# A change to a kernel

A Trainium2 kernel in Tile. Each change is traced through the code before it is run; then its result is given, and at the end why.

## The inputs

From the reference program:

~~~python
D_MODEL = 2048
BATCH = 1
SEQ = 256
DEPTH = 2
N_A_LAYERS = DEPTH // 2
N_B_LAYERS = DEPTH - N_A_LAYERS
MEM_LEN = 256
MEM_HEADS = 4
MEM_HEAD_DIM = 128
MEM_WIDTH = MEM_HEADS * MEM_HEAD_DIM
MIX_WIDTH = D_MODEL
POOL_WIDTH = MIX_WIDTH - MEM_WIDTH
POOL_WINDOWS = (2, 4, 8, 16)
N_POOL_GROUPS = len(POOL_WINDOWS)
POOL_GROUP = POOL_WIDTH // N_POOL_GROUPS
DIFF_HEAD_DIM = 64
DIFF_V_DIM = 2 * DIFF_HEAD_DIM
DIFF_HEADS = POOL_WIDTH // DIFF_V_DIM
DIFF_QK_WIDTH = DIFF_HEADS * DIFF_HEAD_DIM
DIFF_V_WIDTH = DIFF_HEADS * DIFF_V_DIM
KV_WIDTH = 2 * DIFF_QK_WIDTH + DIFF_V_WIDTH
ROPE_THETA = 500000.0
ROPE_DIM = DIFF_HEAD_DIM // 4
D_FF = 4 * D_MODEL
Q_BLOCK = 128
EPS = 1e-6
NEG_INF = -1e30
kernel_name = 'yoco_pool_diffattn_memory_hybrid'
_drawn_inputs = setup_inputs
def setup_inputs(seed: int = 0) -> dict:
    key = jax.random.key(seed)
    ks = jax.random.split(key, 20)
    f32 = jnp.float32
    def nrm(k, shape, scale):
        return jax.random.normal(k, shape, f32) * scale
    def gain(k, shape, noise=0.02):
        return 1.0 + noise * jax.random.normal(k, shape, f32)
    return {
        'x': nrm(ks[0], (BATCH, SEQ, D_MODEL), 1.0),
        'mem': nrm(ks[1], (BATCH, MEM_LEN, D_MODEL), 1.0),
        'mix_norm': gain(ks[2], (DEPTH, D_MODEL)),
        'w_in': nrm(ks[3], (DEPTH, D_MODEL, MIX_WIDTH), D_MODEL ** -0.5),
        'w_out': nrm(ks[4], (DEPTH, MIX_WIDTH, D_MODEL), 0.5 * MIX_WIDTH ** -0.5),
        'mem_norm': gain(ks[5], (DEPTH, D_MODEL)),
        'w_mem_kv': nrm(ks[6], (DEPTH, D_MODEL, 2 * MEM_WIDTH), D_MODEL ** -0.5),
        'mem_q_norm': gain(ks[7], (DEPTH, MEM_HEAD_DIM)),
        'mem_k_norm': gain(ks[8], (DEPTH, MEM_HEAD_DIM)),
        'ffn_norm': gain(ks[9], (DEPTH, D_MODEL)),
        'w_ff1': nrm(ks[10], (DEPTH, D_MODEL, D_FF), D_MODEL ** -0.5),
        'w_ff2': nrm(ks[11], (DEPTH, D_FF, D_MODEL), 0.5 * D_FF ** -0.5),
        'pool_w': nrm(ks[12], (N_A_LAYERS, N_POOL_GROUPS, POOL_GROUP, POOL_GROUP), POOL_GROUP ** -0.5),
        'pool_scale': gain(ks[13], (N_A_LAYERS, POOL_WIDTH), 0.1),
        'kv_norm': gain(ks[14], (D_MODEL,)),
        'w_kv': nrm(ks[15], (D_MODEL, KV_WIDTH), D_MODEL ** -0.5),
        'k_norm': gain(ks[16], (DIFF_HEAD_DIM,)),
        'q_norm': gain(ks[17], (N_B_LAYERS, DIFF_HEAD_DIM)),
        'diff_lambda': nrm(ks[18], (N_B_LAYERS, 4, DIFF_HEAD_DIM), 0.1),
        'subln_norm': gain(ks[19], (N_B_LAYERS, DIFF_V_DIM)),
    }
def setup_inputs(seed=0):
    import zlib
    import numpy as np
    out = dict(_drawn_inputs(seed))
    spreads = {}
    factors = {'mix_norm': 6.318,
     'mem_norm': 8.0,
     'mem_q_norm': 8.0,
     'mem_k_norm': 8.0,
     'ffn_norm': 3.539,
     'kv_norm': 8.0,
     'k_norm': 8.0,
     'q_norm': 8.0,
     'subln_norm': 8.0}
    for name, (base, spread) in spreads.items():
        noise = np.random.default_rng([zlib.crc32(name.encode()), seed]).standard_normal(out[name].shape)
        drawn = base * np.exp(spread * noise) if base else spread * noise
        out[name] = __import__('jax').numpy.asarray(drawn.astype(out[name].dtype))
    for name, factor in factors.items():
        out[name] = (out[name] * factor).astype(out[name].dtype)
    return out
~~~

## The kernel

This version passes the check below. Parts that the changes do not touch are left out, as marked.

~~~python
import math
from contextlib import ExitStack
import numpy as np
import concourse.bass as bass
import concourse.tile as tile
from concourse import mybir
from concourse._compat import with_exitstack
F32 = mybir.dt.float32
F32R = mybir.dt.float32r
BF16 = mybir.dt.bfloat16
AF = mybir.ActivationFunctionType
ALU = mybir.AluOpType
AX = mybir.AxisListType
PSUM = bass.MemoryType.PSUM
P = 128
T = 256
NK = 16
HEADS = 12
EPS = 1e-6
LAM_INIT = 0.8 - 0.6 * math.exp(-0.3)
NH = 725
NBLK = 5796
# ... lines 23 to 32 stand in the diff
    def __init__(self, nc, wst, wpool):
        self.nc, self.wst, self.wpool = nc, wst, wpool
        self.order = []
        self.pos = 0
        self.loaded = 0
        self.raw = {}
        self.split = {}
        self.done = 0
    def load(self, upto):
        while self.loaded < min(upto, NH):
# ... lines 43 to 49 stand in the diff
        nq = NBLK // 4
        while self.done < min(q + 1 + self.AHEAD, nq):
            i = self.done
            self.load(i // 2 + 3)
            src = self.raw[i // 2][:, (i % 2) * 512 : (i % 2) * 512 + 512]
            hi = self.wpool.tile([P, 512], F32R, tag="hi", bufs=5, name=f"hi{i}")
            lo = self.wpool.tile([P, 512], F32R, tag="lo", bufs=5, name=f"lo{i}")
            self.nc.scalar.copy(hi, src)
            self.nc.vector.tensor_sub(lo, src, hi.bitcast(F32))
            self.split[i] = (hi, lo)
            if i % 2:
                del self.raw[i // 2]
            self.done += 1
    def block(self, what):
        q, j = divmod(self.pos, 4)
        self.fill(q)
        self.order.append(what)
        self.pos += 1
        hi, lo = self.split[q]
        s = slice(j * P, j * P + P)
        if j == 3:
            del self.split[q]
        return hi[:, s], lo[:, s]
    def wide(self, what):
        q, j = divmod(self.pos, 4)
        assert j == 0
        self.fill(q)
        self.order.append(what)
# ... lines 78 to 84 stand in the diff
    wp = ctx.enter_context(tc.tile_pool(name="wp", bufs=1))
    tp = ctx.enter_context(tc.tile_pool(name="tp", bufs=1))
    pp = ctx.enter_context(tc.tile_pool(name="pp", bufs=1, space=PSUM))
    nc.scalar.preload_act_table_set("natural_log_exp_and_others")
    feed = Feed(nc, wst, wp)
    pend = {}
    now = [0]
    def at(d, fn):
        pend.setdefault(now[0] + d, []).append(fn)
    def tick():
        now[0] += 1
        for fn in pend.pop(now[0], []):
            fn()
# ... lines 98 to 104 stand in the diff
    def stt(out, a, s, b, op0, op1, **kw):
# ... lines 106 to 118 stand in the diff
    ones_b = cp.tile([P, P], F32, name="ones_b")
    eps = cp.tile([P, 1], F32, name="eps")
    lnc = cp.tile([P, 1], F32, name="lnc")
    nc.vector.memset(ones_d, 1.0 / 2048)
    nc.vector.memset(eps, EPS)
    nc.vector.memset(lnc, LNC)
    nc.gpsimd.memset(ones_h, 1.0 / 128)
    nc.gpsimd.memset(ones_b, 0.0)
    nc.gpsimd.memset(ones_b[0:64, 0:64], 1.0 / 64)
    nc.gpsimd.memset(ones_b[64:128, 64:128], 1.0 / 64)
    def gcol(c):
        return param[:, c : c + 1]
    def rsqrt(out, mean):
        l = vt("rs_l")
        nc.scalar.activation(l, mean, AF.Ln, bias=eps)
        h = vt("rs_h")
        nc.scalar.activation(h, l, AF.Exp, bias=lnc, scale=-0.5)
        t = vt("rs_t")
        nc.scalar.activation(t, h, AF.Square)
# ... lines 138 to 143 stand in the diff
        nc.scalar.activation(dst[:, 0:T], src, AF.Copy, scale=g)
        stt(dst[:, T : 2 * T], src, g, dst[:, 0:T].bitcast(F32), ALU.mult, ALU.subtract)
    def split_plain(dst, src):
        nc.scalar.copy(dst[:, 0:T], src)
        nc.vector.tensor_sub(dst[:, T : 2 * T], src, dst[:, 0:T].bitcast(F32))
    def a_part(ps, w, l, n, ks, xs, first=True, last=True):
        for i, k in enumerate(ks):
            hi, lo = feed.block((w, l, k, n, 1))
            nc.tensor.matmul(ps, hi, xs[:, k, :], start=first and i == 0, stop=False)
            nc.tensor.matmul(
                ps[:, T : 2 * T], lo, xs[:, k, 0:T], start=False, stop=last and i == len(ks) - 1
            )
            if feed.pos % 4 == 0:
                tick()
    def c_tile(ps, w, l, n, ks, xs):
        for i, k in enumerate(ks):
            hi, lo = feed.block((w, l, k, n, 1))
            nc.tensor.matmul(ps[:, 0:T], hi, xs[:, k, 0:T], start=i == 0, stop=False)
            nc.tensor.matmul(ps[:, 0:T], hi, xs[:, k, T : 2 * T], start=False, stop=False)
# ... lines 163 to 187 stand in the diff
    def columns(name, bc):
        t = pp.tile([P, 512], F32, tag="t", bufs=1, name="tc_" + name)
        for i in range(2):
# ... lines 191 to 222 stand in the diff
        def turn():
            t4 = pp.tile([P, 2, T], F32, tag="t", bufs=1, name="mt")
            for mb in range(2):
                for t in range(2):
                    nc.tensor.transpose(
                        t4[:, mb, t * P : t * P + P], e[:, t, mb * P : mb * P + P], ident
                    )
            nc.scalar.copy(pT, t4)
        def pv():
            o = pp.tile([P, T], F32, tag="o", bufs=1, name="mo")
            for mb in range(2):
# ... lines 234 to 260 stand in the diff
        def up(q):
            z = sp.tile([P, NK, 512], F32R, tag=sz[q % 2], name=f"z{l}_{q}")
            zs[q] = z
            for i in range(NK):
# ... lines 265 to 279 stand in the diff
            for n in range(NK):
                ps = mmt("ff2")
                for i in range(NK):
                    hi, lo = feed.block(("w_ff2", l, q * NK + i, n, 1))
                    nc.tensor.matmul(ps, hi, z[:, i, :], start=i == 0, stop=False)
                    nc.tensor.matmul(
                        ps[:, T : 2 * T], lo, z[:, i, 0:T], start=False, stop=i == NK - 1
                    )
                    if feed.pos % 4 == 0:
                        tick()
                resid_add(ps, n)
                if done:
                    done(n)
# ... lines 293 to 300 left out
    big = sp.tile([P, 6144], F32, tag="big", name="big0")
# ... lines 302 to 306 left out
    mk = big[:, 3264:4288].rearrange("p (h t) -> p h t", h=4)
    ebuf = [
        big[:, 4288 + i * 512 : 4800 + i * 512].rearrange("p (a t) -> p a t", a=2) for i in range(2)
    ]
    pTb = big[:, 5312:5824].rearrange("p (a t) -> p a t", a=2)
    for u in ups:
# ... lines 313 to 376 stand in the diff
        up = ups[g % 2]
# ... lines 378 to 384 stand in the diff
            d = 1 << s
            lo = 2 * d - 1
            nxt = sbs[s % 2]
            nc.vector.tensor_add(nxt[:, :, lo:], cur[:, :, lo:], cur[:, :, lo - d : 272 - d])
            cur = nxt
        res = sbs[(g + 1) % 2][:, :, 16:]
        stt(res, cur[:, :, 16:], 1.0 / w, up[:, :, 16:], ALU.mult, ALU.subtract)
        inv = const[:, C_INV : C_INV + w].unsqueeze(1).to_broadcast([P, 3, w])
        nc.vector.tensor_mul(res[:, :, 0:w], cur[:, :, 16 : 16 + w], inv)
# ... lines 394 to 402 stand in the diff
                nc.tensor.matmul(ps[:, 0:T], hi, x_i[:, 0:T], start=i == 0, stop=False)
                nc.tensor.matmul(ps[:, 0:T], hi, x_i[:, T : 2 * T], start=False, stop=False)
# ... lines 405 to 412 stand in the diff
    group_u(1)
# ... lines 414 to 428 stand in the diff
    down(lambda n: resid_done(n, [(x_kv, G_KV), (x_mx, G_MIX + 16)]))
    kv = sp.tile([P, 6144], F32, tag="big", name="big1")
    kT = kv[:, 0:3072].rearrange("p (c t) -> p c t", c=12)
    vv = kv[:, 3072:6144].rearrange("p (a d) -> p a d", a=2)
    def rope_tables(g, scale):
        tabs = []
        for i, c in enumerate((C_COS, C_SIN)):
            t = cp.tile([P, T], F32, tag=f"rope{i}", name=f"rope{i}")
            nc.vector.tensor_scalar(
                out=t, in0=const[:, c : c + T], scalar1=gcol(g + i), scalar2=scale,
                op0=ALU.mult, op1=ALU.mult,
            )
# ... lines 441 to 447 stand in the diff
        nc.scalar.activation(sq, raw, AF.Square)
        sh = vt("qk_sh")
        nc.vector.stream_shuffle(sh, raw, swap)
        t1 = vt("qk_t1")
        nc.gpsimd.tensor_mul(t1, raw, tabs[0])
        nc.vector.tensor_mul(sh, sh, tabs[1])
        t3 = vt("qk_t3")
        nc.vector.tensor_add(t3, t1, sh)
        def stats():
            st = stat("st_qk")
            nc.tensor.matmul(st, ones_b, sq, start=True, stop=True)
            y = vt("qk_y")
            rsqrt(y, st)
            nc.vector.tensor_mul(dst, t3, y)
        at(lag, stats)
    mems1 = sp.tile([P, NK, 512], F32R, tag="S0", name="mems1")
    def mem_again(p):
        t = wp.tile([P, 4, T], F32, tag="raw", bufs=3, name="memraw1")
        nc.sync.dma_start(t, memT[:, 4 * p : 4 * p + 4, :])
        for k in range(4):
            at(
                6 + 2 * k,
# ... lines 470 to 491 stand in the diff
    mqg1 = mem_gain(1)
# ... lines 493 to 499 stand in the diff
    for t in range(2):
        nc.scalar.activation(mv1[:, t, :], ps[t], AF.Copy, scale=mem_c[0][:, t : t + 1])
    e1b = [att[:, 2048 + i * 512 : 2560 + i * 512].rearrange("p (m t) -> p m t", m=2) for i in range(2)]
    e0b = [att[:, 3072 + i * 256 : 3328 + i * 256].rearrange("p (m t) -> p m t", m=2) for i in range(2)]
    ab = [att[:, 3584 + i * 384 : 3968 + i * 384] for i in range(2)]
    aTb = [att[:, 4352 + i * 384 : 4736 + i * 384] for i in range(2)]
# ... lines 506 to 533 stand in the diff
            for m, q in enumerate((q1, q2)):
                kk = kT[hh : hh + 64, 6 * m + j, :]
                nc.tensor.matmul(s1[:, m, :], q[hh : hh + 64, P:T], kk, start=True, stop=False)
                nc.tensor.matmul(s1[:, m, P:T], idb, mkb, start=False, stop=True)
            for m, q in enumerate((q1, q2)):
# ... lines 539 to 556 stand in the diff
                stt(dst, e[:, 0, :], zr[:, 2 * i : 2 * i + 1], e[:, 1, :], ALU.mult, ALU.add)
        def turn():
            t3 = pp.tile([P, 384], F32, tag="t", bufs=1, name="dt")
            for i in range(3):
# ... lines 561 to 624 stand in the diff
    c = np.zeros((P, NCST), np.float32)
    c[:, C_ID : C_ID + P] = np.eye(P)
    c[:, C_MASK : C_MASK + P] = np.where(np.arange(P)[None, :] > np.arange(P)[:, None], -1e30, 0.0)
    pos = np.arange(T, dtype=np.float32)
    inv = np.float32(500000.0) ** (-(np.arange(8, dtype=np.float32) * np.float32(2.0)) / np.float32(16.0))
    ang = (pos[:, None] * inv[None, :].astype(np.float32)).astype(np.float32)
    cos, sin = np.cos(ang).T, np.sin(ang).T
# ... lines 632 to 639 left out
def _params(a):
    p = np.zeros((P, NPAR), np.float32)
    for l in range(2):
        p[:, G_MIX + 16 * l : G_MIX + 16 * l + 16] = a["mix_norm"][l].reshape(16, P).T
        p[:, G_MEM + 16 * l : G_MEM + 16 * l + 16] = a["mem_norm"][l].reshape(16, P).T
        p[:, G_FFN + 16 * l : G_FFN + 16 * l + 16] = a["ffn_norm"][l].reshape(16, P).T
        p[:, G_MQ + l] = a["mem_q_norm"][l]
        p[:, G_MK + l] = a["mem_k_norm"][l]
    p[:, G_KV : G_KV + 16] = a["kv_norm"].reshape(16, P).T
    p[:, G_PS : G_PS + 12] = a["pool_scale"][0].reshape(12, P).T
    turn = np.arange(64)
    turn[0:8], turn[8:16] = np.arange(8, 16), np.arange(0, 8)
    for c, g in ((G_QN, a["q_norm"][0]), (G_KN, a["k_norm"])):
        for b in (0, 64):
# ... lines 654 to 660 stand in the diff
    from concourse.bass_utils import run_bass_kernel_spmd as _run
    a = {k: np.asarray(v) for k, v in inputs.items()}
    def chunks(v):
        return np.ascontiguousarray(v.reshape(T, NK, P).transpose(2, 1, 0))
    arrays = {
# ... lines 666 to 671 stand in the diff
    args = [
        nc.dram_tensor(n, v.shape, mybir.dt.from_np(v.dtype), kind="ExternalInput").ap()
        for n, v in arrays.items()
    ]
    args.append(nc.dram_tensor("in_w", (NH, P, 1024), F32, kind="ExternalInput").ap())
    args.append(nc.dram_tensor("out_y", (P, NK, T), F32, kind="ExternalOutput").ap())
    with tile.TileContext(nc) as tc:
        order = trunk(tc, *args)
    w = np.zeros((NH, P, 1024), np.float32)
    mats = {n: a[n] for n in ("w_in", "w_out", "w_mem_kv", "w_ff1", "w_ff2")}
# ... lines 682 to 693 left out
~~~

## The check

Each version is built for the chip and then run in the instruction-level simulator with its race detector on. The run must end, and the outputs must be finite and agree with the reference within bounds. A version can fail by a data race, a semaphore race, a deadlock, NaN or inf, wrong values, a read of memory that it has not written, or a refusal by the build. The simulator fills memory that was never written with NaN and refuses most reads of bytes that still belong to an earlier tile. Tile gives a tile its slot at its first write; tiles of one tag take their slots in the order in which the code first writes them, while other ready work may be reordered; a deadlock over slots is found when the kernel is built. The race detector takes semaphore waits and drains, with what follows from them, as order. Queue order serves between TensorE's matmuls and transposes, except in the row-tile case below; on another engine it does not order a compute instruction's write after an earlier compute instruction's read, whatever the distance. It also counts as data races, when nothing orders them, two engines on one PSUM bank and 32-partition quadrant, reads included; two matmuls from different row tiles of one tiling mode into one bank and quadrant; and two Pool instructions in which different Q7 cores both read or both write the same 16 partitions, the cores being counted from each operand's start partition. A wait on an engine's compute instruction covers its earlier compute instructions. Most reads of SBUF or PSUM bytes last written under another tensor's name are refused, padding included.

## Change 1, to the kernel above

~~~diff
--- before.py
+++ after.py
@@ -23,10 +23,11 @@
 CN = 0.5 ** (1.0 / 3.0)
 LNC = math.log(CN)
 G_MIX, G_MEM, G_FFN, G_KV = 0, 32, 64, 96
-G_PS, G_MQ, G_MK, G_QN, G_KN, G_SUB, G_LAM = 112, 124, 126, 128, 130, 132, 133
-NPAR = G_LAM + 256
+G_PS, G_MQ, G_MK, G_QN, G_KN, G_SUB = 112, 124, 126, 128, 130, 132
+NPAR = 133
 C_ID, C_MASK, C_COS, C_SIN, C_INV = 0, 128, 256, 512, 768
 NCST = 784
+NLAM = 256
 WIN = (2, 4, 8, 16)
 class Feed:
     AHEAD = 4
@@ -43,7 +44,10 @@
             h = self.loaded
             n = min(1024, (NBLK - 8 * h) * P)
             t = self.wpool.tile([P, 1024], F32, tag="raw", bufs=3, name=f"raw{h}")
-            self.nc.sync.dma_start(t[:, :n], self.wst[h, :, :n])
+            step = 512 if h == 0 else 1024
+            for c in range(0, n, step):
+                m = min(step, n - c)
+                self.nc.sync.dma_start(t[:, c : c + m], self.wst[h, :, c : c + m])
             self.raw[h] = t
             self.loaded += 1
     def fill(self, q):
@@ -78,7 +82,7 @@
         self.pos += 4
         return self.split.pop(q)
 @with_exitstack
-def trunk(ctx: ExitStack, tc: tile.TileContext, xT, memT, par, cst, wst, yT):
+def trunk(ctx: ExitStack, tc: tile.TileContext, xT, memT, par, lam, cst, wst, yT):
     nc = tc.nc
     cp = ctx.enter_context(tc.tile_pool(name="cp", bufs=1))
     sp = ctx.enter_context(tc.tile_pool(name="sp", bufs=1))
@@ -98,7 +102,7 @@
     def flush():
         while pend:
             tick()
-    def vt(name, bufs=12):
+    def vt(name, bufs=9):
         return tp.tile([P, T], F32, tag="v", bufs=bufs, name=name)
     def mmt(name):
         return pp.tile([P, 512], F32, tag="mm", bufs=3, name=name)
@@ -106,13 +110,22 @@
         nc.vector.scalar_tensor_tensor(out=out, in0=a, scalar=s, in1=b, op0=op0, op1=op1, **kw)
     param = cp.tile([P, NPAR], F32, name="param")
     const = cp.tile([P, NCST], F32, name="const")
-    nc.gpsimd.dma_start(param, par)
-    memraw = sp.tile([P, 2 * NK, T], F32, tag="S1", name="memraw")
-    for p in range(4):
-        nc.sync.dma_start(memraw[:, 4 * p : 4 * p + 4, :], memT[:, 4 * p : 4 * p + 4, :])
-        feed.load(min(p + 1, 3))
+    lamt = cp.tile([P, NLAM], F32, name="lamt")
+    memraw = sp.tile([P, NK, T], F32, tag="S1", name="memraw")
+    resid = cp.tile([P, NK, T], F32, name="resid")
+    nc.sync.dma_start(param, par)
+    def load_mem(k, n):
+        nc.sync.dma_start(memraw[:, k : k + n, :], memT[:, k : k + n, :])
+    def load_x(k, n):
+        nc.sync.dma_start(resid[:, k : k + n, :], xT[:, k : k + n, :])
+    load_mem(0, 1)
+    feed.load(1)
+    load_mem(1, 2)
+    feed.load(2)
+    load_mem(3, 2)
+    feed.load(3)
     nc.gpsimd.dma_start(const, cst)
-    resid = cp.tile([P, NK, T], F32, name="resid")
+    nc.gpsimd.dma_start(lamt, lam)
     ident = const[:, C_ID : C_ID + P]
     ones_d = cp.tile([P, P], F32, name="ones_d")
     ones_h = cp.tile([P, P], F32, name="ones_h")
@@ -138,6 +151,14 @@
         t2 = vt("rs_t2")
         stt(t2, mean, EPS, t, ALU.add, ALU.mult)
         stt(out, t2, 3.0 * CN * CN, h, ALU.subtract, ALU.mult, reverse0=True)
+    def rsqrt_cols(out, v):
+        n = v.shape[-1]
+        w = [tp.tile([P, 8], F32, tag="w8", bufs=8, name="rc")[:, :n] for _ in range(4)]
+        nc.scalar.activation(w[0], v, AF.Ln)
+        nc.scalar.activation(w[1], w[0], AF.Exp, bias=lnc, scale=-0.5)
+        nc.vector.tensor_mul(w[2], w[1], w[1])
+        nc.vector.tensor_mul(w[3], w[2], v)
+        stt(out, w[3], 3.0 * CN * CN, w[1], ALU.subtract, ALU.mult, reverse0=True)
     def stat(name):
         return pp.tile([P, T], F32, tag="st", bufs=1, name=name)
     def split_gain(dst, src, g):
@@ -163,25 +184,21 @@
             nc.tensor.matmul(ps[:, 0:T], lo, xs[:, k, 0:T], start=False, stop=i == len(ks) - 1)
             if feed.pos % 4 == 0:
                 tick()
+    def wide_step(ps, what, xs, k):
+        hi, lo = feed.wide(what)
+        for t in range(2):
+            xh = xs[:, k, t * P : t * P + P]
+            xl = xs[:, k, T + t * P : T + t * P + P]
+            nc.tensor.matmul(ps[t], xl, hi, start=k == 0, stop=False)
+            nc.tensor.matmul(ps[t], xh, hi, start=False, stop=False)
+            nc.tensor.matmul(ps[t], xh, lo, start=False, stop=k == NK - 1)
+        tick()
     def b_tile(ps, w, l, c, xs):
         for k in range(NK):
-            hi, lo = feed.wide((w, l, k, c, 4))
-            for t in range(2):
-                xh = xs[:, k, t * P : t * P + P]
-                xl = xs[:, k, T + t * P : T + t * P + P]
-                nc.tensor.matmul(ps[t], xh, hi, start=k == 0, stop=False)
-                nc.tensor.matmul(ps[t], xl, hi, start=False, stop=False)
-                nc.tensor.matmul(ps[t], xh, lo, start=False, stop=k == NK - 1)
-            tick()
-    def sum_squares_piece(src, scratch, out):
-        nc.scalar.activation(scratch, src, AF.Square)
-        nc.vector.tensor_reduce(
-            out=out, in_=scratch.rearrange("p k t -> p t k"), axis=AX.X, op=ALU.add
-        )
-    def rstd_from(name, parts):
+            wide_step(ps, (w, l, k, c, 4), xs, k)
+    def rstd_from(name):
         st = stat("st_" + name)
-        for i, a in enumerate(parts):
-            nc.tensor.matmul(st, ones_d, a, start=i == 0, stop=i == len(parts) - 1)
+        nc.tensor.matmul(st, ones_d, acc[name], start=True, stop=True)
         r = cp.tile([P, T], F32, tag="r_" + name, name="r_" + name)
         rsqrt(r, st)
         return r
@@ -191,32 +208,52 @@
             nc.tensor.transpose(t[:, i * P : i * P + P], bc[:, i * P : i * P + P], ident)
         col = cp.tile([P, 2], F32, tag="c_" + name, name="c_" + name)
         nc.vector.tensor_copy(col, t.rearrange("p (a b) -> p a b", b=P)[:, 0:2, 0])
-        return col
-    def mem_norm(src, r, gain, dst):
-        raw = vt("mn_raw")
-        nc.vector.tensor_mul(raw, src, r)
+        col2 = cp.tile([P, 2], F32, tag="d_" + name, name="d_" + name)
+        nc.vector.tensor_mul(col2, col, col)
+        return col, col2
+    def mem_norm(src, r, gain, dst, lag=2):
+        nc.vector.tensor_mul(dst, src, r)
         sq = vt("mn_sq")
-        nc.scalar.activation(sq, raw, AF.Square)
+        nc.scalar.activation(sq, dst, AF.Square)
         def stats():
             st = stat("st_mn")
             nc.tensor.matmul(st, ones_h, sq, start=True, stop=True)
             y = vt("mn_y")
             rsqrt(y, st)
-            stt(dst, raw, gain, y, ALU.mult, ALU.mult)
-        at(2, stats)
-    def mem_head(q, k, v, e, pT, out, lag):
+            stt(dst, dst, gain, y, ALU.mult, ALU.mult)
+        at(lag, stats)
+    def mem_head(src, gq, cols, k, v, e, pT, out):
+        q = tp.tile([P, T], F32, tag="q", bufs=2, name="mq")
+        sq = vt("mq_sq")
+        nc.scalar.activation(q, src, AF.Copy, scale=gq)
+        nc.scalar.activation(sq, src, AF.Square)
+        y = tp.tile([P, 2], F32, tag="m2", bufs=12, name="mq_y")
+        def stats():
+            st = stat("st_mq")
+            for t in range(2):
+                nc.tensor.matmul(
+                    st[:, 2 * t : 2 * t + 2], sq[:, t * P : t * P + P], ones_h[:, 0:2],
+                    start=True, stop=True,
+                )
+            v2 = tp.tile([P, 2], F32, tag="m2", bufs=12, name="mq_v")
+            nc.vector.tensor_mul(v2, st[:, 0:4].rearrange("p (a b) -> p a b", b=2)[:, :, 0], cols[1])
+            nc.vector.tensor_scalar_add(v2, v2, EPS)
+            rsqrt_cols(y, v2)
+            nc.vector.tensor_mul(y, y, cols[0])
         def scores():
             s = pp.tile([P, 2, T], F32, tag="s", bufs=2, name="ms")
             for t in range(2):
                 nc.tensor.matmul(s[:, t, :], q[:, t * P : t * P + P], k, start=True, stop=True)
-            m = tp.tile([P, 2], F32, tag="m2", bufs=4, name="mm_max")
+            m = tp.tile([P, 2], F32, tag="m2", bufs=12, name="mm_max")
             nc.vector.tensor_reduce(out=m, in_=s, axis=AX.X, op=ALU.max, negate=True)
-            z = tp.tile([P, 2], F32, tag="m2", bufs=4, name="mm_sum")
+            nc.vector.tensor_mul(m, m, y)
+            z = tp.tile([P, 2], F32, tag="m2", bufs=12, name="mm_sum")
             for t in range(2):
                 nc.scalar.activation(
-                    e[:, t, :], s[:, t, :], AF.Exp, bias=m[:, t : t + 1], accum_out=z[:, t : t + 1]
+                    e[:, t, :], s[:, t, :], AF.Exp, bias=m[:, t : t + 1], scale=y[:, t : t + 1],
+                    accum_out=z[:, t : t + 1],
                 )
-            zr = tp.tile([P, 2], F32, tag="m2", bufs=4, name="mm_rec")
+            zr = tp.tile([P, 2], F32, tag="m2", bufs=12, name="mm_rec")
             nc.vector.reciprocal(zr, z)
             for t in range(2):
                 nc.vector.tensor_scalar_mul(e[:, t, :], e[:, t, :], zr[:, t : t + 1])
@@ -234,27 +271,33 @@
                 nc.tensor.matmul(o, v(mb), pT[:, mb, :], start=mb == 0, stop=mb == 1)
             nc.scalar.copy(out[:, 0:T], o)
             nc.vector.tensor_sub(out[:, T : 2 * T], o, out[:, 0:T].bitcast(F32))
-        at(lag, scores)
-        at(lag + 2, turn)
-        at(lag + 4, pv)
+        at(1, stats)
+        at(2, scores)
+        at(5, turn)
+        at(6, pv)
     def mem_gain(l):
         g = cp.tile([P, 1], F32, tag=f"mqg{l}", name=f"mqg{l}")
         nc.vector.tensor_scalar_mul(g, gcol(G_MQ + l), 128.0 ** -0.5)
         return g
     acc = {}
+    def add_square(key, src, first, act=False):
+        if first:
+            acc[key] = tp.tile([P, T], F32, tag="acc", bufs=2, name="acc")
+            nc.gpsimd.tensor_mul(acc[key], src, src)
+            return
+        sq = tp.tile([P, T], F32, tag="psq", bufs=3, name="psq")
+        if act:
+            nc.scalar.activation(sq, src, AF.Square)
+        else:
+            nc.gpsimd.tensor_mul(sq, src, src)
+        nc.gpsimd.tensor_add(acc[key], acc[key], sq)
     def resid_add(ps, n):
         nc.vector.tensor_add(resid[:, n, :], resid[:, n, :], ps[:, 0:T])
         nc.vector.tensor_add(resid[:, n, :], resid[:, n, :], ps[:, T : 2 * T])
     def resid_done(n, splits):
         for dst, g in splits:
             split_gain(dst[:, n, :], resid[:, n, :], gcol(g + n))
-        if n == 0:
-            acc[0] = tp.tile([P, T], F32, tag="acc", name="acc")
-            nc.gpsimd.tensor_mul(acc[0], resid[:, n, :], resid[:, n, :])
-        else:
-            sq = tp.tile([P, T], F32, tag="psq", bufs=2, name="psq")
-            nc.gpsimd.tensor_mul(sq, resid[:, n, :], resid[:, n, :])
-            nc.gpsimd.tensor_add(acc[0], acc[0], sq)
+        add_square("x", resid[:, n, :], n == 0)
     def ffn(l, xs, sz, last):
         zs = {}
         r = [None]
@@ -265,15 +308,15 @@
                 ps = mmt("ff1")
                 a_part(ps, "w_ff1", l, q * NK + i, range(NK), xs)
                 if r[0] is None:
-                    r[0] = rstd_from("x", [acc[0]])
+                    r[0] = rstd_from("x")
                 c = vt("ff_c")
                 nc.scalar.copy(c, ps[:, T : 2 * T])
                 y = vt("ff_y")
                 nc.vector.tensor_add(y, ps[:, 0:T], c)
                 stt(y, y, 0.0, r[0], ALU.max, ALU.mult)
-                nc.scalar.activation(z[:, i, 0:T], y, AF.Square)
                 z2 = vt("ff_z2")
-                nc.gpsimd.tensor_mul(z2, y, y)
+                nc.scalar.activation(z2, y, AF.Square)
+                nc.scalar.copy(z[:, i, 0:T], z2)
                 nc.vector.tensor_sub(z[:, i, T : 2 * T], z2, z[:, i, 0:T].bitcast(F32))
         def down(q, done):
             z = zs.pop(q)
@@ -313,64 +356,53 @@
         nc.vector.memset(u[:, :, 0:16], 0.0)
     mv = cp.tile([P, 2, 512], F32, name="mv")
     mems = sp.tile([P, NK, 512], F32R, tag="S0", name="mems0")
-    parts = []
-    for p in range(4):
-        for k in range(4 * p, 4 * p + 4):
-            split_gain(mems[:, k, :], memraw[:, k, :], gcol(G_MEM + k))
     xs = sp.tile([P, NK, 512], F32R, tag="S2", name="xs0")
-    mem_r = [None]
-    mem_c = [None]
-    def mem_stats():
-        for p in range(4):
-            a = vt("msq")
-            sum_squares_piece(
-                memraw[:, 4 * p : 4 * p + 4, :], memraw[:, NK + 4 * p : NK + 4 * p + 4, :], a
-            )
-            parts.append(a)
-    at(1, mem_stats)
-    xparts = []
-    def load_x(p):
-        nc.sync.dma_start(resid[:, 4 * p : 4 * p + 4, :], xT[:, 4 * p : 4 * p + 4, :])
-    def x_sq(p):
-        a = vt("xsq")
-        sum_squares_piece(
-            resid[:, 4 * p : 4 * p + 4, :], memraw[:, NK + 4 * p : NK + 4 * p + 4, :], a
-        )
-        xparts.append(a)
-    for p in range(4):
-        at(5 + 2 * p, lambda p=p: load_x(p))
-        at(16 + 3 * p, lambda p=p: x_sq(p))
-        for k in range(4 * p, 4 * p + 4):
-            at(
-                8 + 2 * p + k,
-                lambda k=k: split_gain(xs[:, k, :], resid[:, k, :], gcol(G_MIX + k)),
-            )
-    r_x = [None]
-    def x_stats():
-        r_x[0] = rstd_from("x", xparts)
-    at(27, x_stats)
+    def mem_chunk(k):
+        split_gain(mems[:, k, :], memraw[:, k, :], gcol(G_MEM + k))
+        add_square("mem", memraw[:, k, :], k == 0)
+    def x_chunk(k):
+        split_gain(xs[:, k, :], resid[:, k, :], gcol(G_MIX + k))
+        add_square("x", resid[:, k, :], k == 0, act=True)
+    mem_chunk(0)
+    kps = [mmt("mk0") for _ in range(3)] + [pp.tile([P, 512], F32, tag="o", bufs=1, name="mk0")]
+    vps = [pp.tile([P, 512], F32, tag="s", bufs=2, name="mv0") for _ in range(2)]
+    for k in range(NK):
+        if k + 1 < NK:
+            mem_chunk(k + 1)
+        if k % 2 == 0 and k + 5 < NK:
+            load_mem(k + 5, min(2, NK - k - 5))
+        if k % 2 == 0:
+            load_x(k, 2)
+        if k >= 4:
+            x_chunk(k - 4)
+        for n in range(4):
+            hi, lo = feed.block(("w_mem_kv", 0, k, n, 1))
+            ps = kps[n][:, 0:T]
+            nc.tensor.matmul(ps, hi, mems[:, k, 0:T], start=k == 0, stop=False)
+            nc.tensor.matmul(ps, hi, mems[:, k, T : 2 * T], start=False, stop=False)
+            nc.tensor.matmul(ps, lo, mems[:, k, 0:T], start=False, stop=k == NK - 1)
+        tick()
+        wide_step(vps, ("w_mem_kv", 0, k, 1, 4), mems, k)
+    for k in range(12, NK):
+        x_chunk(k)
+    mem_r = rstd_from("mem")
+    mem_c = columns("mem", mem_r)
     for n in range(4):
-        ps = mmt("mk0")
-        a_part_ps = ps
-        c_tile(ps, "w_mem_kv", 0, n, range(NK), mems)
-        if n == 0:
-            mem_r[0] = rstd_from("mem", parts)
-            mem_c[0] = columns("mem", mem_r[0])
-        mem_norm(ps[:, 0:T], mem_r[0], gcol(G_MK + 0), mk[:, n, :])
-    ps = [mmt("mv0a"), mmt("mv0b")]
-    b_tile(ps, "w_mem_kv", 0, 1, mems)
+        mem_norm(kps[n][:, 0:T], mem_r, gcol(G_MK + 0), mk[:, n, :], 2 + n)
     for t in range(2):
-        nc.scalar.activation(mv[:, t, :], ps[t], AF.Copy, scale=mem_c[0][:, t : t + 1])
+        nc.scalar.activation(mv[:, t, :], vps[t], AF.Copy, scale=mem_c[0][:, t : t + 1])
     cat = sp.tile([P, NK, 512], F32R, tag="S0", name="cat0")
     mqg0 = mem_gain(0)
+    r_x = c_x = None
     for h in range(4):
         ps = mmt("mq0")
         c_tile(ps, "w_in", 0, 12 + h, range(NK), xs)
-        q = tp.tile([P, T], F32, tag="q", bufs=2, name="mq")
-        mem_norm(ps[:, 0:T], r_x[0], mqg0, q)
+        if h == 0:
+            r_x = rstd_from("x")
+            c_x = columns("x", r_x)
         mem_head(
-            q, mk[:, h, :], lambda mb, h=h: mv[:, mb, h * P : h * P + P], ebuf[h % 2], pTb,
-            cat[:, 12 + h, :], 5,
+            ps[:, 0:T], mqg0, c_x, mk[:, h, :], lambda mb, h=h: mv[:, mb, h * P : h * P + P],
+            ebuf[h % 2], pTb, cat[:, 12 + h, :],
         )
     pooled = sp.tile([P, 12, 512], F32R, tag="S1", name="pooled")
     def group_u(g):
@@ -378,7 +410,7 @@
         for c in range(3):
             ps = mmt("u")
             c_tile(ps, "w_in", 0, 3 * g + c, range(NK), xs)
-            nc.vector.tensor_mul(up[:, c, 16:], ps[:, 0:T], r_x[0])
+            nc.vector.tensor_mul(up[:, c, 16:], ps[:, 0:T], r_x)
         w = WIN[g]
         cur = up
         for s in range(g + 1):
@@ -394,9 +426,9 @@
         nc.vector.tensor_sub(res[:, :, 0:w], res[:, :, 0:w], up[:, :, 16 : 16 + w])
         for c in range(3):
             split_plain(pooled[:, 3 * g + c, :], res[:, c, :])
-    def group_w(g):
+    def group_w(g, tag="mm"):
         for n in range(3):
-            ps = mmt("pw")
+            ps = pp.tile([P, 512], F32, tag=tag, bufs=2 if tag == "s" else 3, name="pw")
             for i in range(3):
                 hi, lo = feed.block(("pool_w", g, i, n, 1))
                 x_i = pooled[:, 3 * g + i, :]
@@ -405,8 +437,21 @@
                 nc.tensor.matmul(ps[:, 0:T], lo, x_i[:, 0:T], start=False, stop=i == 2)
                 if feed.pos % 4 == 0:
                     tick()
-            g_ps = gcol(G_PS + 3 * g + n)
-            split_gain(cat[:, 3 * g + n, :], ps[:, 0:T], g_ps)
+            split_gain(cat[:, 3 * g + n, :], ps[:, 0:T], gcol(G_PS + 3 * g + n))
+    def out_tiles(l, cat, ks, lead, fx, between):
+        first = [mmt("wo") for _ in range(3)]
+        for n in range(3):
+            a_part(first[n], "w_out", l, n, ks[:lead], cat, last=False)
+        between()
+        for n in range(NK):
+            if n < 3:
+                ps = first[n]
+                a_part(ps, "w_out", l, n, ks[lead:], cat, first=False)
+            else:
+                ps = mmt("wo")
+                a_part(ps, "w_out", l, n, ks, cat)
+            resid_add(ps, n)
+            resid_done(n, [(fx, G_FFN + 16 * l)])
     group_u(3)
     group_u(2)
     group_w(3)
@@ -414,15 +459,12 @@
     group_w(2)
     group_u(0)
     group_w(1)
-    group_w(0)
-    flush()
+    def last_group():
+        group_w(0, "s")
+        flush()
     fx = sp.tile([P, NK, 512], F32R, tag="S2", name="fx0")
     order0 = [9, 10, 11, 6, 7, 8, 3, 4, 5, 12, 13, 14, 15, 0, 1, 2]
-    for n in range(NK):
-        ps = mmt("wo0")
-        a_part(ps, "w_out", 0, n, order0, cat)
-        resid_add(ps, n)
-        resid_done(n, [(fx, G_FFN)])
+    out_tiles(0, cat, order0, 13, fx, last_group)
     down = ffn(0, fx, ("S1", "S0"), False)
     x_kv = sp.tile([P, NK, 512], F32R, tag="S2", name="x_kv")
     x_mx = sp.tile([P, NK, 512], F32R, tag="S1", name="x_mx")
@@ -441,7 +483,7 @@
             tabs.append(t)
         return tabs
     swap = [i + 8 for i in range(8)] + list(range(8)) + list(range(16, 32))
-    def qk_norm(src, r, tabs, dst, lag=2):
+    def k_norm(src, r, tabs, dst, lag=2):
         raw = tp.tile([P, T], F32, tag="raw2", bufs=3, name="qk_raw")
         nc.vector.tensor_mul(raw, src, r)
         sq = vt("qk_sq")
@@ -470,22 +512,22 @@
                 lambda k=k: split_gain(mems1[:, 4 * p + k, :], t[:, k, :], gcol(G_MEM + 16 + 4 * p + k)),
             )
     for p in range(4):
-        at(4 + 8 * p, lambda p=p: mem_again(p))
+        at(46 + 9 * p, lambda p=p: mem_again(p))
     r1 = None
     ktab = rope_tables(G_KN, 1.0)
     for n in range(12):
         ps = mmt("k1")
         c_tile(ps, "w_kv", 0, n, range(NK), x_kv)
         if r1 is None:
-            r1 = rstd_from("x", [acc[0]])
-            col1 = columns("x", r1)
-        qk_norm(ps[:, 0:T], r1, ktab, kT[:, n, :])
+            r1 = rstd_from("x")
+            c1 = columns("x", r1)
+        k_norm(ps[:, 0:T], r1, ktab, kT[:, n, :])
     for c in range(3):
         ps = [mmt("v1a"), mmt("v1b")]
         b_tile(ps, "w_kv", 0, 3 + c, x_kv)
         for t in range(2):
             nc.scalar.activation(
-                vv[:, t, 512 * c : 512 * c + 512], ps[t], AF.Copy, scale=col1[:, t : t + 1]
+                vv[:, t, 512 * c : 512 * c + 512], ps[t], AF.Copy, scale=c1[0][:, t : t + 1]
             )
     att = sp.tile([P, 8192], F32, tag="S2", name="att")
     mk1 = att[:, 0:1024].rearrange("p (h t) -> p h t", h=4)
@@ -493,7 +535,7 @@
     for n in range(4):
         ps = mmt("mk1")
         c_tile(ps, "w_mem_kv", 1, n, range(NK), mems1)
-        mem_norm(ps[:, 0:T], mem_r[0], gcol(G_MK + 1), mk1[:, n, :])
+        mem_norm(ps[:, 0:T], mem_r, gcol(G_MK + 1), mk1[:, n, :])
     ps = [mmt("mv1a"), mmt("mv1b")]
     b_tile(ps, "w_mem_kv", 1, 1, mems1)
     mv1 = att[:, 1024:2048].rearrange("p (a d) -> p a d", a=2)
@@ -506,28 +548,63 @@
     pT1 = att[:, 5120:5632].rearrange("p (a t) -> p a t", a=2)
     qb = [att[:, 5632 + i * 256 : 5888 + i * 256] for i in range(6)]
     em1 = [att[:, 7168 + i * 512 : 7680 + i * 512].rearrange("p (a t) -> p a t", a=2) for i in range(2)]
-    lp = param[:, G_LAM : G_LAM + 256].rearrange("p (a d) -> p a d", a=4)
-    ld = tp.tile([P, 2], F32, tag="m2", bufs=4, name="ld")
+    lp = lamt.rearrange("p (a d) -> p a d", a=4)
+    ld = tp.tile([P, 2], F32, tag="m2", bufs=12, name="ld")
     for i in range(2):
         lt = vt("lt")
         nc.vector.tensor_mul(lt[:, 0:64], lp[:, 2 * i, :], lp[:, 2 * i + 1, :])
         nc.vector.tensor_reduce(out=ld[:, i : i + 1], in_=lt[:, 0:64], axis=AX.X, op=ALU.add)
-    le = tp.tile([P, 2], F32, tag="m2", bufs=4, name="le")
+    le = tp.tile([P, 2], F32, tag="m2", bufs=12, name="le")
     nc.scalar.activation(le, ld, AF.Exp)
     nlam = cp.tile([P, 1], F32, name="nlam")
     nc.vector.tensor_sub(nlam, le[:, 1:2], le[:, 0:1])
     nc.vector.tensor_scalar_add(nlam, nlam, -LAM_INIT)
     gsub = cp.tile([P, 1], F32, name="gsub")
     nc.vector.tensor_scalar_mul(gsub, gcol(G_SUB), 1.0 - LAM_INIT)
+    ones_p = cp.tile([P, 2], F32, name="ones_p")
+    nc.vector.tensor_copy(ones_p, ones_b[:, 0:P:64])
     idb = cp.tile([P, P], BF16, name="idb")
     nc.vector.tensor_copy(idb, ident)
     mkb = cp.tile([P, P], BF16, name="mkb")
     nc.vector.tensor_copy(mkb, const[:, C_MASK : C_MASK + P])
     cat1 = sp.tile([P, NK, 512], F32R, tag="S0", name="cat1")
-    def diff_head(h, q1, q2, lag):
+    def q_rope(src, dst, sq):
+        raw = tp.tile([P, T], F32, tag="raw2", bufs=3, name="q_raw")
+        nc.scalar.copy(raw, src)
+        nc.scalar.activation(sq, raw, AF.Square)
+        sh = vt("q_sh")
+        nc.vector.stream_shuffle(sh, raw, swap)
+        t1 = vt("q_t1")
+        nc.gpsimd.tensor_mul(t1, raw, qtab[0])
+        nc.vector.tensor_mul(sh, sh, qtab[1])
+        nc.vector.tensor_add(dst, t1, sh)
+    def pair_stats(sqs, y):
+        def go():
+            st = stat("st_q")
+            for t in range(2):
+                for m in range(2):
+                    c = 4 * t + 2 * m
+                    nc.tensor.matmul(
+                        st[:, c : c + 2], sqs[m][:, t * P : t * P + P], ones_p,
+                        start=True, stop=True,
+                    )
+            v = tp.tile([P, 8], F32, tag="w8", bufs=8, name="pv")
+            for t in range(2):
+                nc.vector.tensor_scalar(
+                    out=v[:, 4 * t : 4 * t + 4], in0=st[:, 4 * t : 4 * t + 4],
+                    scalar1=c1[1][:, t : t + 1], scalar2=EPS, op0=ALU.mult, op1=ALU.add,
+                )
+            rsqrt_cols(y, v)
+            for t in range(2):
+                nc.vector.tensor_scalar_mul(
+                    y[:, 4 * t : 4 * t + 4], y[:, 4 * t : 4 * t + 4], c1[0][:, t : t + 1]
+                )
+        return go
+    def diff_head(h, q1, q2, y, lag):
         hh = (h % 2) * 64
         j = h // 2
         e1, e0, a, aT = e1b[h % 2], e0b[h % 2], ab[h % 2], aTb[h % 2]
+        yh = y.rearrange("p (t m h) -> p t m h", t=2, m=2)[:, :, :, h % 2]
         def scores():
             s1 = pp.tile([P, 2, T], F32, tag="s", bufs=2, name="s1")
             s0 = pp.tile([P, 2, P], F32, tag="s", bufs=2, name="s0")
@@ -539,18 +616,20 @@
                 kk = kT[hh : hh + 64, 6 * m + j, 0:P]
                 nc.tensor.matmul(s0[:, m, :], q[hh : hh + 64, 0:P], kk, start=True, stop=False)
                 nc.tensor.matmul(s0[:, m, :], idb, mkb, start=False, stop=True)
-            mx = tp.tile([P, 4], F32, tag="m4", bufs=4, name="mx")
-            z = tp.tile([P, 4], F32, tag="m4", bufs=4, name="z")
-            for i, s, e in ((0, s1, e1), (2, s0, e0)):
-                nc.vector.tensor_reduce(out=mx[:, i : i + 2], in_=s, axis=AX.X, op=ALU.max, negate=True)
+            mx = tp.tile([P, 4], F32, tag="m4", bufs=6, name="mx")
+            z = tp.tile([P, 4], F32, tag="m4", bufs=6, name="z")
+            for i, t, s, e in ((0, 1, s1, e1), (2, 0, s0, e0)):
+                mi = mx[:, i : i + 2]
+                nc.vector.tensor_reduce(out=mi, in_=s, axis=AX.X, op=ALU.max, negate=True)
+                nc.vector.tensor_mul(mi, mi, yh[:, t, :])
                 for m in range(2):
                     nc.scalar.activation(
-                        e[:, m, :], s[:, m, :], AF.Exp,
-                        bias=mx[:, i + m : i + m + 1], accum_out=z[:, i + m : i + m + 1],
+                        e[:, m, :], s[:, m, :], AF.Exp, bias=mx[:, i + m : i + m + 1],
+                        scale=yh[:, t, m : m + 1], accum_out=z[:, i + m : i + m + 1],
                     )
-            zr = tp.tile([P, 4], F32, tag="m4", bufs=4, name="zr")
+            zr = tp.tile([P, 4], F32, tag="m4", bufs=6, name="zr")
             nc.vector.reciprocal(zr, z)
-            zl = tp.tile([P, 2], F32, tag="m2", bufs=4, name="zl")
+            zl = tp.tile([P, 2], F32, tag="m2", bufs=12, name="zl")
             nc.vector.tensor_scalar_mul(zl, zr.rearrange("p (i m) -> p i m", m=2)[:, :, 1], nlam)
             for i, e, dst in ((0, e1, a[:, P : P + T]), (1, e0, a[:, 0:P])):
                 nc.vector.tensor_scalar_mul(e[:, 1, :], e[:, 1, :], zl[:, i : i + 1])
@@ -561,64 +640,65 @@
                 nc.tensor.transpose(t3[:, i * P : i * P + P], a[:, i * P : i * P + P], ident)
             nc.scalar.copy(aT, t3)
         def pv():
-            o = pp.tile([P, T], F32, tag="o", bufs=1, name="do")
+            o = pp.tile([P, 2, P], F32, tag="o", bufs=1, name="do")
             hs = slice(h * P, h * P + P)
-            nc.tensor.matmul(o, vv[:, 0, hs], aT[:, 0:T], start=True, stop=False)
-            nc.tensor.matmul(o[:, P:T], vv[:, 1, hs], aT[:, T : T + P], start=False, stop=True)
-            osb = tp.tile([P, T], F32, tag="osb", bufs=2, name="osb")
+            nc.tensor.matmul(o[:, 0, :], aT[:, 0:P], vv[:, 0, hs], start=True, stop=True)
+            nc.tensor.matmul(o[:, 1, :], aT[:, P:T], vv[:, 0, hs], start=True, stop=False)
+            nc.tensor.matmul(o[:, 1, :], aT[:, T : T + P], vv[:, 1, hs], start=False, stop=True)
+            osb = tp.tile([P, 2, P], F32, tag="osb", bufs=2, name="osb")
             nc.vector.tensor_copy(osb, o)
-            sq = vt("o_sq")
-            nc.scalar.activation(sq, osb, AF.Square)
-            def stats():
-                st = stat("st_o")
-                nc.tensor.matmul(st, ones_h, sq, start=True, stop=True)
-                y = vt("o_y")
-                rsqrt(y, st)
-                f = vt("o_f")
-                stt(f, osb, gsub, y, ALU.mult, ALU.mult)
-                split_plain(cat1[:, h, :], f)
-            at(3, stats)
+            ss = tp.tile([P, 2], F32, tag="m2", bufs=12, name="o_ss")
+            junk = vt("o_sq")
+            for t in range(2):
+                nc.scalar.activation(
+                    junk[:, t * P : t * P + P], osb[:, t, :], AF.Square, accum_out=ss[:, t : t + 1]
+                )
+            v = tp.tile([P, 2], F32, tag="m2", bufs=12, name="o_v")
+            nc.vector.tensor_scalar(
+                out=v, in0=ss, scalar1=1.0 / P, scalar2=EPS, op0=ALU.mult, op1=ALU.add
+            )
+            yo = tp.tile([P, 2], F32, tag="m2", bufs=12, name="o_y")
+            rsqrt_cols(yo, v)
+            for t in range(2):
+                nc.vector.tensor_scalar_mul(osb[:, t, :], osb[:, t, :], yo[:, t : t + 1])
+            def back():
+                f = pp.tile([P, T], F32, tag="st", bufs=1, name="o_t")
+                for t in range(2):
+                    nc.tensor.transpose(f[:, t * P : t * P + P], osb[:, t, :], ident)
+                split_gain(cat1[:, h, :], f, gsub)
+            at(4, back)
         at(lag, scores)
         at(lag + 3, turn)
         at(lag + 4, pv)
     qtab = rope_tables(G_QN, 0.125)
-    nq = 0
     for j in range(6):
-        qs = []
+        qs, sqs = [], []
         for m in range(2):
             ps = mmt("q1")
             c_tile(ps, "w_in", 1, 6 * m + j, range(NK), x_mx)
-            q = qb[nq % 6]
-            nq += 1
-            qk_norm(ps[:, 0:T], r1, qtab, q)
+            q = qb[(2 * j + m) % 6]
+            sq = tp.tile([P, T], F32, tag="qsq", bufs=3, name="qsq")
+            q_rope(ps[:, 0:T], q, sq)
             qs.append(q)
-        diff_head(2 * j, qs[0], qs[1], 5)
-        diff_head(2 * j + 1, qs[0], qs[1], 9)
+            sqs.append(sq)
+        y = tp.tile([P, 8], F32, tag="y8", bufs=3, name="y8")
+        at(1, pair_stats(sqs, y))
+        diff_head(2 * j, qs[0], qs[1], y, 2)
+        diff_head(2 * j + 1, qs[0], qs[1], y, 5)
     for h in range(4):
         ps = mmt("mq1")
         c_tile(ps, "w_in", 1, 12 + h, range(NK), x_mx)
-        q = tp.tile([P, T], F32, tag="q", bufs=2, name="mq")
-        mem_norm(ps[:, 0:T], r1, mqg1, q)
         mem_head(
-            q, mk1[:, h, :], lambda mb, h=h: mv1[:, mb, h * P : h * P + P], em1[h % 2], pT1,
-            cat1[:, 12 + h, :], 5,
+            ps[:, 0:T], mqg1, c1, mk1[:, h, :], lambda mb, h=h: mv1[:, mb, h * P : h * P + P],
+            em1[h % 2], pT1, cat1[:, 12 + h, :],
         )
     fx1 = sp.tile([P, NK, 512], F32R, tag="S1", name="fx1")
-    lead = [mmt("wo1") for _ in range(3)]
-    for n in range(3):
-        a_part(lead[n], "w_out", 1, n, range(12), cat1, last=False)
-    flush()
-    for n in range(NK):
-        if n < 3:
-            ps = lead[n]
-            a_part(ps, "w_out", 1, n, range(12, 16), cat1, first=False)
-        else:
-            ps = mmt("wo1")
-            a_part(ps, "w_out", 1, n, range(NK), cat1)
-        resid_add(ps, n)
-        resid_done(n, [(fx1, G_FFN + 16)])
+    out_tiles(1, cat1, list(range(NK)), 12, fx1, flush)
     down = ffn(1, fx1, ("S2", "S0"), True)
-    down(lambda n: nc.gpsimd.dma_start(yT[:, n, :], resid[:, n, :]))
+    def store(n):
+        queue = nc.sync if n >= 13 else nc.gpsimd
+        queue.dma_start(yT[:, n, :], resid[:, n, :])
+    down(store)
     assert feed.pos == NBLK, feed.pos
     return feed.order
 def _constants():
@@ -654,7 +734,6 @@
             p[b : b + 64, c] = g
             p[b : b + 64, c + 1] = g[turn]
     p[:, G_SUB] = a["subln_norm"][0]
-    p[:, G_LAM:] = a["diff_lambda"][0].reshape(1, 256)
     return p
 def kernel(**inputs):
     import concourse.bacc as _bacc
@@ -666,6 +745,7 @@
         "in_x": chunks(a["x"][0]),
         "in_mem": chunks(a["mem"][0]),
         "in_par": _params(a),
+        "in_lam": np.ascontiguousarray(np.broadcast_to(a["diff_lambda"][0].reshape(1, NLAM), (P, NLAM))),
         "in_cst": _constants(),
     }
     nc = _bacc.Bacc("TRN2", target_bir_lowering=False, num_devices=1)
~~~

### Trace

1. Hunks in order.
 - Constants: `NPAR = 133`, lambdas move to a new `lamt` and `in_lam`.
 - Feed: raw 0 arrives by two DMAs.
 - `vt` bufs 12 to 9. `memraw` halves. `param` moves to the sync queue. `load_mem` is new, and `load_x` now takes `(k, n)`.
 - New `rsqrt_cols` (tag `w8`, 8 slots). `wide_step` swaps two matmuls. `rstd_from` reads `acc[name]`. `columns` returns two tiles.
 - `mem_norm` works in place. `mem_head` moves its norm to per-query columns.
 - `add_square`: `acc` 2 slots, `psq` 3. The ffn square goes through `z2`.
 - The layer-0 memory projection runs k-outer on banks `mm`×3, `o`, `s`×2.
 - `group_w(0)` uses tag `s` between lead tiles in `out_tiles`. `mem_again` ticks move to 46 + 9p.
 - `q_rope`, `pair_stats`, `diff_head` with `y`, pv transposed, `back` on `st`. The last three stores go on sync.

2. Constants and arguments. `G_SUB` is 132, the last column of 133. `arrays` gives x, mem, par, lam, cst, matching `xT, memT, par, lam, cst`. `lamt` is [128,256] and `lp` splits it 4×64. These fit.

3. Raw loads. For h=0 the pieces are 0:512 and 512:1024. For h=724, n = (5796−5792)·128 = 512, so one piece. Every byte that is split was loaded.

4. Space in bytes per partition, each small tile counted as 32.
 - cp: 544 + 3136 + 1024 + 16384 + 1536 + 64 (eps, lnc) + 4096 (mv) + 2048 (r_) + 128 (c_, d_) + 64 + 2048 (rope) + 64 + 32 (ones_p) + 512 = 31680.
 - sp: 3·32768 + 24576 = 122880. wp: 12288 + 20480 = 32768.
 - tp: v 9216, q 2048, m2 384, w8 256, acc 2048, psq 3072, raw2 3072, qsq 3072, y8 96, osb 2048, m4 192 = 25504.
 - The total is 212832, against about 208 KiB, the usable figure in the Trainium skill's SBUF page. By this sum it just fits. Small tiles cost less if padding is lighter. Lines 293-300 and 302-306 are left out; this sum shows no overflow, but the margin is thin.

5. Is every chunk loaded before its split? Before the loop chunks 0, 1-2 and 3-4 arrive. At k=0,2,4,6,8,10 `load_mem(k + 5, ...)` brings 5-6, 7-8, 9-10, 11-12, 13-14 and 15. `mem_chunk(5)` comes at k=4 and chunk 15 at k=14. `load_x(k, 2)` covers all 16 by k=14. `x_chunk(k - 4)` trails by four, and 12..15 follow the loop. No read precedes its writer in the code.

6. PSUM in that loop. Tags hold mm 3 + s 2 + o 1 + t 1 + st 1 = 8 banks. `kps` takes three mm and o; `vps` takes both s. Each has its own bank and `start` only at k=0, so no open group clears another. `rstd_from("mem")` and `columns` use st and t, which are free. `pend` is empty during the loop, so nothing asks for o or s. Before the first `mq0` tile needs mm, `mem_norm`'s immediate multiply has read `kps`. Slot wait chain: no cycle.

7. Feed order: each k records four width-1 blocks, then one width-4 entry, so `j == 0` holds at `wide`. The count is 16·8 = 128 as before, so `NBLK` holds.

8. Can nine `v` slots stall? After the loop four `mn_sq` live with lags 2 to 5. The first stats add rs_l, rs_h, rs_t, rs_t2 and y: at most 9 even without early release. After the first c_tile, four ticks have passed and one `mn_sq` remains when `rstd_from("x")` adds four. `k_norm` holds sq and t3 with five more in stats: 7. Enough.

9. `mem_head` math. st columns 2t are sum(sq)/128 per token, with tokens on partitions. Then `v2` = mean·r² + EPS, and y = rsqrt·r. Scores use q times gain, bias −max·y, and y is positive. `rsqrt_cols` gives (3CN²−CN²)·CN = 2CN³ = 1 times v^-0.5. The second `start=True` in st clears bits, not data, as the Trainium skill's PSUM page says, so the first columns survive.
 Ordering by ticks: head 0 is issued at tick 4, mk 3 finishes at 5, scores come at 6. Head h+1 starts four ticks later; its scores use the other `ebuf`, and its turn at +9 follows pv at +6. The values are right.

10. `acc` and r tiles. "mem" and "x" take the two slots; the second "x" reuses mem's slot after `rstd_from("mem")`. `r_x` is rewritten in ffn after group_u's last use. `c_x` is rewritten only at `c1`. `mem_c[0]` is still the column used by the layer-1 scaling. Closed by the tuple return.

11. `out_tiles`. `order0[:13]` omits 0, 1, 2, which `last_group` writes before `ks[lead:]` is read. Three mm tiles stay open while `group_w(0, "s")` turns over two s banks; no mm is requested inside. Layer 1's lead reads chunks 0..11: head 11's `back` is due at 5+4+4 = 13 ticks after its issue, and four mem tiles give 16 ticks. Chunk 15 is written within the lead's 9 ticks, before its read.

12. Diff heads. `ones_b[:, 0:P:64]` takes columns 0 and 64, each 1/64 over one half. st column 4t+2m+h matches `"p (t m h)"`. `pair_stats` comes at tick 1, scores at 2 and 5. The mask −1e30 times positive y makes Exp zero, not NaN. Can `osb` with two slots block? pv at 6 and 9, back at 10 and 13, next pv at 14: two live at most. `qsq` pairs end by tick 1 of the next tile, with three slots.

13. pv: `aT[:, 0:P]` holds keys 0 to 127 for query block 0, and P:T and T:T+P hold the two key blocks for query block 1. `o[:, 0, :]` is finished before the second start in that bank, and data are kept. `ss`/128 is the mean over the 128 value columns, and `back` transposes to feature-major for `gsub`. Correct layout.

14. `mem_again`: the last split is at 46+27+6+6 = 85 of 96 ticks, before `mk1` reads `mems1`. Two memraw1 overlap for three ticks and leave one raw slot, so the feed slows but advances. S0's earlier z is already consumed.

15. Engines. GpSimd's new operands (`resid`, `memraw`, `psq`, `acc`) are all SBUF. VectorE has one PSUM tensor per instruction, as in `tensor_mul(v2, st..., cols[1])`. Tile supplies the semaphores for each.

16. Weighing: no fault follows from a printed line. The riskiest access is the st/s/o reuse in the k-outer loop, closed by the empty `pend` and the immediate `nc.vector.tensor_mul(dst, src, r)`. The thin space margin is the residual risk. The forecast is that the version passes.

Verdict before the run: it passes the check (chance of passing: 79 in 100).

### Result

The version passed the check.

## Why change 1 passed

A near version deadlocked:

~~~text
DeadlockException: Deadlock detected!
Tile rope0_13241 (needed by I-13242, InstTensorScalarPtr from kernel.py::481) is waiting for a slot of tag 'rope0' (without tag= or offset=, a tile's tag is its name) of pool 'cp' (bufs=1); all of that tag's slots are held by rope0_10974.
Tile rope1_13243 (needed by I-13244, InstTensorScalarPtr from kernel.py::481) is waiting for a slot of tag 'rope1' (without tag= or offset=, a tile's tag is its name) of pool 'cp' (bufs=1); all of that tag's slots are held by rope1_10976.
Tile st_mn_842 (needed by I-843, InstMatmult from kernel.py::221) is waiting for a slot of tag 'st' of pool 'pp' (bufs=1); all of that tag's slots are held by st_mn_806.
[cut]
~~~

From that version to this one:

~~~diff
--- before.py
+++ after.py
@@ -213,8 +213,7 @@
         return col, col2
     def mem_norm(src, r, gain, dst, lag=2):
-        raw = vt("mn_raw")
-        nc.vector.tensor_mul(raw, src, r)
+        nc.vector.tensor_mul(dst, src, r)
         sq = vt("mn_sq")
-        nc.scalar.activation(sq, raw, AF.Square)
+        nc.scalar.activation(sq, dst, AF.Square)
         def stats():
             st = stat("st_mn")
@@ -222,5 +221,5 @@
             y = vt("mn_y")
             rsqrt(y, st)
-            stt(dst, raw, gain, y, ALU.mult, ALU.mult)
+            stt(dst, dst, gain, y, ALU.mult, ALU.mult)
         at(lag, stats)
     def mem_head(src, gq, cols, k, v, e, pT, out):
@@ -373,8 +372,8 @@
         if k % 2 == 0 and k + 5 < NK:
             load_mem(k + 5, min(2, NK - k - 5))
-        if 2 <= k and k % 2 == 0:
-            load_x(k - 2, 2)
-        if k >= 6:
-            x_chunk(k - 6)
+        if k % 2 == 0:
+            load_x(k, 2)
+        if k >= 4:
+            x_chunk(k - 4)
         for n in range(4):
             hi, lo = feed.block(("w_mem_kv", 0, k, n, 1))
@@ -385,7 +384,6 @@
         tick()
         wide_step(vps, ("w_mem_kv", 0, k, 1, 4), mems, k)
-    load_x(14, 2)
-    for k in range(10, NK):
-        at(k - 9, lambda k=k: x_chunk(k))
+    for k in range(12, NK):
+        x_chunk(k)
     mem_r = rstd_from("mem")
     mem_c = columns("mem", mem_r)
~~~

The tightest place was the `v` tag, cut to `bufs=9`, when four `mem_norm` calls are issued back to back with lags 2 to 5. The near version wrote `raw = vt("mn_raw")` and a `sq` for each call, so eight slots were held.

The first `stats` frees its `sq` after the matmul. Once the Ln result is released, four raws, three `sq`, `h` and `t` fill all nine. `t2` needs a tenth slot, `t` is released only by `t2`, and raw 0 only by the final `stt`. That `t2` also reads `mean`, so `st` stays held: the message's `st_mn_842` waiting on `st_mn_806`. The rope waits likely follow from it. The message's uncut lines do not name `v`; the slot count comes from the code, and tiles of one tag take slots in code order.

`nc.vector.tensor_mul(dst, src, r)` puts the raw value in `mk`, outside that tag. Then three `sq`, `h`, `t` and `t2` make six.

The near version also deferred `x_chunk` 10 to 15 to ticks 1 to 6, while the first `mq0` tile spans four ticks. Its code reads `xs` 13, 14 and 15 before writing them, and `rstd_from("x")` misses squares 14 and 15. That fault is not run; `for k in range(12, NK)` with a direct `x_chunk(k)` excludes it.

On a chip. No chip run of this version is shown, and a pass in the simulator leaves that open.

The trace in hindsight. The forecast was right. Step 8 decided it: four `mn_sq` plus five tiles in the first `stats` give 9 at most, which fits `bufs=9`; step 5 closes the chunk order with "12..15 follow the loop". 

Recounts agree: 212832 bytes, `mem_again` ending at tick 85 of 96, and `osb` backs at 10 and 13 before the next pv at 14.

Step 16 named the `st`/`s`/`o` reuse as riskiest, but the tighter resource was `v`. Step 4 rested partly on left-out lines 293-300 and 302-306. The result settles that doubt for the build, and the doubt whether the slot chains in steps 6, 8 and 14 advance.

To carry over. When a change cuts a tag's slots and issues several deferred helpers before any of their callbacks, count the tiles all of them hold plus the first callback's chain. Check also that each deferred writer comes, in code order, before the loop that reads its chunk.
